# A change to a kernel

A Trainium2 kernel in Tile. Each change is traced through the code before it is run; then its result is given, and at the end why.

## The inputs

From the reference program:

~~~python
D_MODEL = 1024
BATCH = 1
SEQ = 512
DEPTH = 2
MEM_LEN = 256
HEAD_DIM = 64
N_SB_HEADS = 8
N_FOX_HEADS = 8
N_MEM_HEADS = 4
MEM_HEAD_DIM = 128
SB_W = N_SB_HEADS * HEAD_DIM
FOX_W = N_FOX_HEADS * HEAD_DIM
MEM_W = N_MEM_HEADS * MEM_HEAD_DIM
N_BRANCH = 3
IN_W = 3 * SB_W + 3 * FOX_W + N_FOX_HEADS + MEM_W
D_FF = ((8 * D_MODEL // 3 + 127) // 128) * 128
Q_BLOCK = 128
RMS_EPS = 1e-6
kernel_name = 'hybrid_sb_fox_mem_macaron'
_drawn_inputs = setup_inputs
def setup_inputs(seed: int = 0) -> dict:
    key = jax.random.key(seed)
    ks = jax.random.split(key, 32)
    L = DEPTH
    def w(k, shape, fan_in):
        return jax.random.normal(k, shape, jnp.float32) * (fan_in ** -0.5)
    def gain(k, shape):
        return 1.0 + 0.05 * jax.random.normal(k, shape, jnp.float32)
    return {
        'x': jax.random.normal(ks[0], (BATCH, SEQ, D_MODEL), jnp.float32),
        'mem': jax.random.normal(ks[1], (BATCH, MEM_LEN, D_MODEL), jnp.float32),
        'ffn1_pre_g': gain(ks[2], (L, D_MODEL)),
        'ffn1_post_g': gain(ks[3], (L, D_MODEL)),
        'ffn1_w_gate': w(ks[4], (L, D_MODEL, D_FF), D_MODEL),
        'ffn1_w_up': w(ks[5], (L, D_MODEL, D_FF), D_MODEL),
        'ffn1_w_down': w(ks[6], (L, D_FF, D_MODEL), D_FF),
        'mix_pre_g': gain(ks[7], (L, D_MODEL)),
        'mix_post_g': gain(ks[8], (L, D_MODEL)),
        'w_in': w(ks[9], (L, D_MODEL, IN_W), D_MODEL),
        'b_forget': 2.0 + 0.5 * jax.random.normal(ks[10], (L, N_FOX_HEADS), jnp.float32),
        'mem_norm_g': gain(ks[11], (D_MODEL,)),
        'w_mem_kv': w(ks[12], (L, D_MODEL, 2 * MEM_W), D_MODEL),
        'w_gate': w(ks[13], (L, D_MODEL, N_BRANCH * D_MODEL), D_MODEL),
        'b_gate': 0.02 * jax.random.normal(ks[14], (L, N_BRANCH * D_MODEL), jnp.float32),
        'w_br_sb': w(ks[15], (L, SB_W, D_MODEL), SB_W),
        'w_br_fox': w(ks[16], (L, FOX_W, D_MODEL), FOX_W),
        'w_br_mem': w(ks[17], (L, MEM_W, D_MODEL), MEM_W),
        'w_out': w(ks[18], (L, D_MODEL, D_MODEL), D_MODEL),
        'ffn2_pre_g': gain(ks[19], (L, D_MODEL)),
        'ffn2_post_g': gain(ks[20], (L, D_MODEL)),
        'ffn2_w_gate': w(ks[21], (L, D_MODEL, D_FF), D_MODEL),
        'ffn2_w_up': w(ks[22], (L, D_MODEL, D_FF), D_MODEL),
        'ffn2_w_down': w(ks[23], (L, D_FF, D_MODEL), D_FF),
    }
def setup_inputs(seed=0):
    import zlib
    import numpy as np
    out = dict(_drawn_inputs(seed))
    spreads = {}
    factors = {'mem_norm_g': 5.854, 'b_gate': 7.169}
    for name, (base, spread) in spreads.items():
        noise = np.random.default_rng([zlib.crc32(name.encode()), seed]).standard_normal(out[name].shape)
        drawn = base * np.exp(spread * noise) if base else spread * noise
        out[name] = __import__('jax').numpy.asarray(drawn.astype(out[name].dtype))
    for name, factor in factors.items():
        out[name] = (out[name] * factor).astype(out[name].dtype)
    return out
~~~

## The kernel

This version passes the check below. Parts that the changes do not touch are left out, as marked.

~~~python
import math
from contextlib import ExitStack
import concourse.bass as bass
import concourse.tile as tile
from concourse import mybir
from concourse.masks import make_identity
from concourse._compat import with_exitstack
F32 = mybir.dt.float32
F32R = mybir.dt.float32r
BF16 = mybir.dt.bfloat16
AF = mybir.ActivationFunctionType
ALU = mybir.AluOpType
AX = mybir.AxisListType
PSUM = bass.MemoryType.PSUM
P = 128
EPS = 1e-6
@with_exitstack
def kernel_body(
    ctx: ExitStack,
    tc: tile.TileContext,
    x: bass.AP,
    mem: bass.AP,
# ... lines 23 to 45 left out
):
    nc = tc.nc
    _, S, D = x.shape
    M = mem.shape[1]
    L = w_in.shape[0]
    NT = S // P
    ND = D // P
    MT = M // P
    HD = 64
    NP = 4
    NH = 8
    HEAD_ROWS = ((slice(0, HD), slice(HD, P), 0), (slice(HD, P), slice(0, HD), 1))
    NMH = 4
    FF_CHUNKS = (6, 8, 8)
    TRI = (0, 512, 896, 1152)
    TRIW = 1408
    QLO = (0, 128, 256, 256)
    cst = ctx.enter_context(tc.tile_pool(name="cst", bufs=1))
    sb = ctx.enter_context(tc.tile_pool(name="sb", bufs=1))
    ps = ctx.enter_context(tc.tile_pool(name="ps", bufs=1, space=PSUM))
    nc.scalar.preload_act_table_set("natural_log_exp_and_others")
    ident = cst.tile([P, P], F32, name="ident")
    make_identity(nc, ident)
    ident16 = cst.tile([P, P], BF16, name="ident16")
    mean_w = cst.tile([P, P], F32, name="mean_w")
    nc.vector.memset(mean_w[:], 1.0 / D)
    eps_t = cst.tile([P, 1], F32, name="eps_t")
    nc.vector.memset(eps_t[:], EPS)
    one_t = cst.tile([P, 1], F32, name="one_t")
    nc.vector.memset(one_t[:], 1.0)
    negones = cst.tile([P, P], F32R, name="negones")
    negtri = cst.tile([P, P], F32R, name="negtri")
    causal16 = cst.tile([P, P], BF16, name="causal16")
    strict16 = cst.tile([P, P], BF16, name="strict16")
    sel = cst.tile([104, NH], F32R, name="sel")
    def tmp(name):
        return sb.tile([P, S], F32, tag="f32t", bufs=5, name=name)
    BUFS = {"u": 4, "v": 6, "q": 2, "k": 2, "o": 8, "tri": 2, "raw": 2, "rs": 1, "wh": 4, "wl": 4, "f": 4}
    def stile(shape, tag, name, dt=F32R):
        return sb.tile(shape, dt, tag=tag, bufs=BUFS[tag], name=name)
    def blk(tag, name):
        return stile([P, 2, S], tag, name)
    def pbank(tag, name):
        return ps.tile([P, S], F32, tag=tag, bufs=4, name=name)
    gain_srcs = (ffn1_pre_g, ffn1_post_g, mix_pre_g, mix_post_g, ffn2_pre_g, ffn2_post_g)
    LD = L * ND
    gains = cst.tile([P, 6, L, ND], F32, name="gains")
    memg = cst.tile([P, ND], F32, name="memg")
    nbgate = cst.tile([P, L, 3 * ND], F32, name="nbgate")
    bfor = cst.tile([104, L], F32, name="bfor")
    vec0 = cst.tile([LD, P], F32, name="vec0")
    nc.sync.dma_start(vec0[:], gain_srcs[0].rearrange("l (d p) -> (l d) p", p=P))
    def first_gain():
        pt = pbank("z", "vec0_t")
        nc.tensor.transpose(pt[:, 0:LD], vec0[:], ident[0:LD, 0:LD])
        nc.scalar.copy(gains[:, 0].rearrange("p l d -> p (l d)"), pt[:, 0:LD])
# ... lines 102 to 117 left out
    def more_constants():
        nc.vector.tensor_copy(ident16[:], ident[:])
        t0 = tmp("c0")
        nc.vector.memset(t0[:, :P], -1.0)
        nc.vector.tensor_copy(negones[:], t0[:, :P])
        nc.gpsimd.affine_select(out=t0[:, P:2 * P], in_=t0[:, :P], pattern=[[-1, P]], compare_op=ALU.is_ge,
                                fill=0.0, base=0, channel_multiplier=1)
        nc.vector.tensor_copy(negtri[:], t0[:, P:2 * P])
        nc.vector.memset(t0[:, 2 * P:3 * P], 0.0)
        nc.gpsimd.affine_select(out=t0[:, 3 * P:], in_=t0[:, 2 * P:3 * P], pattern=[[-1, P]], compare_op=ALU.is_ge,
                                fill=-1e30, base=0, channel_multiplier=1)
        nc.vector.tensor_copy(causal16[:], t0[:, 3 * P:])
        nc.gpsimd.affine_select(out=t0[:, 3 * P:], in_=t0[:, 2 * P:3 * P], pattern=[[1, P]], compare_op=ALU.is_gt,
                                fill=-1e30, base=0, channel_multiplier=-1)
        nc.vector.tensor_copy(strict16[:], t0[:, 3 * P:])
        t1 = tmp("c1")
        nc.vector.memset(t1[:104, :8], 0.0)
        for c in (0, 32, 64, 96):
            nc.vector.tensor_scalar(t1[c:c + 8, :8], ident[c:c + 8, c:c + 8], -1.0, None, ALU.mult)
        nc.vector.tensor_copy(sel[:], t1[:104, :8])
        nc.vector.memset(bfor[:], 0.0)
        with nc.allow_non_contiguous_dma(reason="small vectors"):
            for c in (0, 32, 64, 96):
                nc.gpsimd.dma_start(bfor[c:c + 8, :], b_forget.rearrange("l h -> h l"))
    HALVES = (slice(0, S // 2), slice(S // 2, S))
    FULL = slice(0, S)
    def halves_of(c):
        return [h for h in HALVES if c.start <= h.start < c.stop]
    def split(h_ap, l_ap, src, scale=None):
        if scale is None:
            nc.scalar.copy(h_ap, src)
            nc.vector.tensor_tensor(l_ap, src, h_ap.bitcast(F32), ALU.subtract)
        else:
            nc.scalar.activation(h_ap, src, AF.Copy, scale=scale)
            nc.vector.scalar_tensor_tensor(l_ap, src, scale, h_ap.bitcast(F32), ALU.mult, ALU.subtract)
    def log1p_exp(t, z, bias=0.0):
        nc.scalar.activation(t, z, AF.Exp, bias=bias)
        nc.vector.tensor_scalar(t, t, 2.0 ** 62, None, ALU.min)
        nc.scalar.activation(t, t, AF.Ln, bias=one_t[:t.shape[0]])
    def sigmoid_neg(t, z, bias):
        log1p_exp(t, z, bias=bias)
        nc.vector.scalar_tensor_tensor(t, z, bias, t, ALU.add, ALU.max)
        nc.scalar.activation(t, t, AF.Exp, scale=-1.0)
    def mm3(pt, lh, ll, rh, rl, start, stop, free=False):
        nc.tensor.matmul(pt, lh, rh, start=start, stop=False, skip_group_check=free)
        nc.tensor.matmul(pt, lh, rl, start=False, stop=False, skip_group_check=free)
        nc.tensor.matmul(pt, ll, rh, start=False, stop=stop, skip_group_check=free)
    def gemm(pt, units, m, act, ks=None):
        last = sum(un.nk for un in units) - 1
        for un in units:
            for k in range(un.nk):
                kk = un.k0 + k
                if ks is not None and kk not in ks:
                    continue
                c = slice(m * P, (m + 1) * P)
                ah, al = act(kk)
                mm3(pt, un.h[:, k, c], un.l[:, k, c], ah, al, kk == 0, kk == last)
                yield 3 * pt.shape[1] * PE_US
    def pair_act(ts):
        return lambda k, c=FULL: (ts[k // 2][:, k % 2, 0, c], ts[k // 2][:, k % 2, 1, c])
    def list_act(ts):
        return lambda k, c=FULL: (ts[k][:, 0, c], ts[k][:, 1, c])
    PE_US = 1 / 2370.0
    class Unit:
        def __init__(self, src, k0, nk, c0, ncol, name, scale=None):
            self.src, self.k0, self.nk, self.c0, self.ncol, self.name, self.scale = src, k0, nk, c0, ncol, name, scale
            self.h = None
        def load(self):
            if self.h is not None:
                return
            shape = [P, self.nk, self.ncol]
            raw = stile(shape, "raw", "raw_" + self.name, F32)
            nc.sync.dma_start(raw[:], self.src[self.k0 * P:(self.k0 + self.nk) * P, self.c0:self.c0 + self.ncol]
                              .rearrange("(k p) c -> p k c", p=P))
            self.h = stile(shape, "wh", "wh_" + self.name)
            self.l = stile(shape, "wl", "wl_" + self.name)
            split(self.h[:], self.l[:], raw[:], scale=self.scale)
    def wpair(src, ktiles, c0, name, scale=None):
        return [Unit(src, k, min(4, ktiles - k), c0, 256, f"{name}_{k}", scale) for k in range(0, ktiles, 4)]
    class Queue:
        AHEAD = 4
        def __init__(self):
            self.jobs, self.at, self.gen, self.hold = [], 0, None, False
        def add(self, units, run):
            self.jobs.append((units, run))
            return len(self.jobs)
        def step(self, limit):
            while True:
                if self.gen is None:
                    if self.at >= limit:
                        return None
                    for un in self.jobs[self.at][0]:
                        un.load()
                    if not self.hold:
                        self.load_ahead()
                    self.gen = self.jobs[self.at][1]()
                for us_ in self.gen:
                    return us_
                self.gen = None
                self.at += 1
        def load_ahead(self):
            ahead, i = 0, self.at + 1
            while i < len(self.jobs) and ahead < self.AHEAD:
                for un in self.jobs[i][0]:
                    un.load()
                    ahead += 1
                i += 1
            self.hold = False
        def until(self, n):
            while self.step(n) is not None:
                pass
        def weave(self, chain, limit):
            t = 0.0
            for kind, us_ in chain:
                if kind == "pe":
                    t += us_
                    continue
                if kind == "load":
                    self.load_ahead()
                    continue
                ready = t + us_
                while t < ready:
                    dt = self.step(limit)
                    t = ready if dt is None else t + dt
    Q = Queue()
    def newton_rstd(r, nt, ms):
        nc.scalar.activation(r, ms, AF.Ln, bias=eps_t[:])
        nc.scalar.activation(r, r, AF.Exp, scale=-0.5)
        nc.vector.scalar_tensor_tensor(nt, ms, EPS, r, ALU.add, ALU.mult)
        nc.vector.scalar_tensor_tensor(nt, nt, -0.5, r, ALU.mult, ALU.mult)
        nc.vector.scalar_tensor_tensor(r, nt, 1.5, r, ALU.add, ALU.mult)
    class Norm:
        def __init__(self, name, tag=None):
            self.name, self.last = name, {}
            self.acc = stile([P, S], tag, "acc_" + name, F32) if tag else tmp("acc_" + name)
        def square(self, d, src, c):
            if d == 0:
                nc.scalar.square(self.acc[:, c], src)
                return
            sq = tmp(f"sq_{self.name}_{d}_{c.start}")
            nc.scalar.square(sq[:, c], src)
            self.accumulate(d, sq[:, c], c)
        def square2(self, i, src, c):
            n = c.stop - c.start
            sq = tmp(f"sq_{self.name}_{i}_{c.start}")
            s2 = sq[:, :2 * n].rearrange("p (e q) -> p e q", e=2)
            nc.scalar.square(s2, src)
            if i == 0:
                nc.gpsimd.tensor_tensor(self.acc[:, c], s2[:, 0], s2[:, 1], ALU.add)
            else:
                for e in range(2):
                    self.accumulate(2 * i + e, s2[:, e], c)
        def accumulate(self, d, sq, c):
            if d == ND - 1:
                self.last[c.start] = sq
            else:
                nc.gpsimd.tensor_tensor(self.acc[:, c], self.acc[:, c], sq, ALU.add)
        def rstd(self, c):
            pt = pbank("z", f"ms_{self.name}_{c.start}")
            nc.tensor.matmul(pt[:, c], mean_w[:], self.acc[:, c], start=True, stop=False)
            nc.tensor.matmul(pt[:, c], mean_w[:], self.last[c.start], start=False, stop=True)
            r = self.acc[:, c]
            newton_rstd(r, tmp(f"nt_{self.name}_{c.start}")[:, c], pt[:, c])
            return r.unsqueeze(1).broadcast_to([P, 2, c.stop - c.start])
    hT = []
    hsave = nc.dram_tensor("hsave", (ND // 2, P, 2, S), F32, kind="Internal").ap()
    def new_h(name):
        hT[:] = [stile([P, 2, S], "o", f"h{name}_{i}", F32) for i in range(ND // 2)]
    def new_f(name):
        return [stile([P, 2, S], "f", f"{name}_{i}", F32) for i in range(ND // 2)]
    class Sub:
        def __init__(self, name, g_post, g_pre, deferred=False):
            self.name, self.g_post, self.g_pre, self.deferred = name, g_post, g_pre, deferred
            self.us, self.turned = [], {}
        def begin(self):
            self.fs, self.nrm = new_f("f" + self.name), Norm("f" + self.name)
        def gained(self, d, c):
            f = self.fs[d // 2][:, d % 2]
            for h in halves_of(c):
                self.nrm.square(d, f[:, h], h)
            nc.scalar.activation(f[:, c], f[:, c], AF.Copy, scale=self.g_post[:, d:d + 1])
        def alloc(self):
            if not self.us:
                self.nxt = Norm("h" + self.name, "rs" if self.deferred else None)
                self.us = [stile([P, 2, 2, S], "u", f"us_{self.name}_{i}") for i in range(ND // 2)]
        def pre_h(self, i, c):
            for e in range(2):
                nc.scalar.activation(self.us[i][:, e, 0, c], hT[i][:, e, c], AF.Copy,
                                     scale=self.g_pre[:, 2 * i + e:2 * i + e + 1])
        def pre_l(self, i, c):
            for e in range(2):
                nc.vector.scalar_tensor_tensor(self.us[i][:, e, 1, c], hT[i][:, e, c],
                                               self.g_pre[:, 2 * i + e:2 * i + e + 1],
                                               self.us[i][:, e, 0, c].bitcast(F32), ALU.mult, ALU.subtract)
        def residual(self, c):
            r = self.nrm.rstd(c)
            for i in range(ND // 2):
                f, h = self.fs[i][:, :, c], hT[i][:, :, c]
                nc.vector.tensor_tensor(f, f, r, ALU.mult)
                nc.vector.tensor_tensor(h, h, f, ALU.add)
                if self.deferred:
                    self.pre_h(i, c)
                    if i > 0:
                        self.pre_l(i - 1, c)
                else:
                    self.nxt.square2(i, h, c)
                    for e in range(2):
                        nc.scalar.activation(f[:, e], h[:, e], AF.Copy, scale=self.g_pre[:, 2 * i + e:2 * i + e + 1])
            if self.deferred:
                self.pre_l(ND // 2 - 1, c)
                for i in range(ND // 2):
                    self.nxt.square2(i, hT[i][:, :, c], c)
        def normed(self, c):
            r = self.nxt.rstd(c)
            for i in range(ND // 2):
                f = self.fs[i][:, :, c]
                nc.vector.tensor_tensor(f, f, r, ALU.mult)
                split(self.us[i][:, :, 0, c], self.us[i][:, :, 1, c], f)
        def token_h(self):
            self.hs = [stile([P, D], "v", f"hs{t}", F32) for t in range(NT)]
            for t in range(NT):
                for hf in range(2):
                    self.turn(hT, t, hf)
                    (nc.scalar.copy if hf else nc.vector.tensor_copy)(self.hs[t][:, hf * S:(hf + 1) * S], self.turned.pop((t, hf))[:])
                    yield 0.45
        def turn(self, src, t, hf):
            pt = self.turned[t, hf] = pbank("z", f"tt{t}_{hf}")
            for e in range(4):
                nc.tensor.transpose(pt[:, e * P:(e + 1) * P], src[2 * hf + e // 2][:, e % 2, t * P:(t + 1) * P], ident[:])
        def finish(self, c):
            tiles = range(c.start // P, c.stop // P)
            yield ("wait", W_RSTD)
            if c == HALVES[0]:
                for t in tiles:
                    self.turn(self.fs, t, 0)
            n = len(tiles)
            pt = pbank("z", f"ms_out{c.start}")
            for i, t in enumerate(tiles):
                for k, sq in enumerate((self.nrm.acc[:, c], self.nrm.last[c.start])):
                    nc.tensor.matmul(pt[:, i:i + 1], sq[:, i * P:(i + 1) * P], mean_w[:, 0:1],
                                     start=(i == 0 and k == 0), stop=(i == n - 1 and k == 1))
            st = sb.tile([P, 2 * n], F32, tag="st4", bufs=4, name=f"rst{c.start}")
            r, nt = st[:, :n], st[:, n:]
            newton_rstd(r, nt, pt[:, :n])
            for hf in range(2):
                for t in tiles:
                    if (t, hf) not in self.turned:
                        self.turn(self.fs, t, hf)
            yield ("pe", 1.5)
            for hf in range(2):
                for i, t in enumerate(tiles):
                    o = self.hs[t][:, hf * S:(hf + 1) * S]
                    nc.vector.scalar_tensor_tensor(o, self.turned.pop((t, hf))[:], r[:, i:i + 1], o, ALU.mult, ALU.add)
                    nc.sync.dma_start(out[0, t * P:(t + 1) * P, hf * S:(hf + 1) * S], o)
            if c == HALVES[0]:
                yield ("wait", 5.0)
                for t in range(c.stop // P, NT):
                    self.turn(self.fs, t, 0)
                yield ("pe", 0.9)
        def factors(self):
            yield ("wait", W_DF0)
            self.nxt.rstd(HALVES[0])
            yield ("pe", 0.9)
            yield ("wait", W_DF1)
            self.nxt.rstd(HALVES[1])
            yield ("pe", 0.9)
        def chain(self, c):
            self.alloc()
            Q.hold = True
            yield ("wait", W_RSTD)
            self.residual(c)
            yield ("load", 0)
            yield ("pe", 0.9)
            if self.deferred:
                if c == HALVES[0]:
                    yield ("wait", W_DF)
                else:
                    yield from self.factors()
                return
            yield ("wait", W_RES)
            self.normed(c)
            yield ("pe", 0.9)
            yield ("wait", W_U)
    W_DF, W_DF0, W_DF1 = 9.0, 4.0, 12.0
    W_RSTD, W_RES, W_U = 2.0, 8.0, 2.5
    def ffn(l, src, wg, wu, wd, dst, name, aside=None):
        hid, st = {}, {}
        tags = ["q"] * 2 + ["k"] * 2 + ["o"] * 4 + ["v"] * 2
        act = lambda k, c=FULL: pair_act(src.us)(k, c)
        def hidden(f, pg, pu):
            s, r = tmp(f"s{name}_{f}"), src.nxt.acc
            nc.vector.tensor_tensor(s[:], pg[:], r[:], ALU.mult)
            nc.scalar.activation(s[:], s[:], AF.Silu)
            nc.vector.tensor_tensor(s[:], pu[:], s[:], ALU.mult)
            nc.gpsimd.tensor_tensor(s[:], s[:], r[:], ALU.mult)
            hid[f] = blk(tags[f % len(tags)], f"hid{name}_{f}")
            split(hid[f][:, 0], hid[f][:, 1], s[:])
            if f == sum(FF_CHUNKS) - 1:
                tc.keep_in_program_order(nc.scalar.preload_act_table_set("natural_log_exp_and_others"))
        def halved(f, ug, uu, half):
            if half == 0:
                st["p"] = [pbank("mm", f"p{x}{name}_{f + m}") for x in "gu" for m in range(2)]
            c = HALVES[half]
            for i, pt in enumerate(st["p"]):
                yield from gemm(pt[:, c], (ug, uu)[i // 2], i % 2, lambda k: act(k, c))
            if half == 1:
                for m in range(2):
                    hidden(f + m, st["p"][m], st["p"][2 + m])
        def gates(f, ug):
            st[f] = [pbank("mm", f"pg{name}_{f + m}") for m in range(2)]
            for m in range(2):
                yield from gemm(st[f][m][:], ug, m, act)
        def ups(f, uu):
            for m in range(2):
                pu = pbank("mm", f"pu{name}_{f + m}")
                yield from gemm(pu[:], uu, m, act)
                hidden(f + m, st[f][m], pu)
        def down_out(ci, d, pt, c):
            if ci == 0 and d == 0:
                dst.begin()
            f = dst.fs[d // 2][:, d % 2, c]
            if ci == 0:
                nc.scalar.copy(f, pt[:, c])
            else:
                nc.vector.tensor_tensor(f, f, pt[:, c], ALU.add)
            if ci == len(FF_CHUNKS) - 1:
                dst.gained(d, c)
        f0, marks = 0, {}
        for ci, nch in enumerate(FF_CHUNKS):
            for f in range(f0, f0 + nch, 2):
                ug = wpair(wg[l], ND, f * P, f"g{name}_{f}")
                uu = wpair(wu[l], ND, f * P, f"u{name}_{f}")
                if f == 0:
                    marks["first_a"] = Q.add(ug + uu, lambda ug=ug, uu=uu: halved(0, ug, uu, 0))
                    marks["first_b"] = Q.add([], lambda ug=ug, uu=uu: halved(0, ug, uu, 1))
                else:
                    Q.add(ug, lambda f=f, ug=ug: gates(f, ug))
                    Q.add(uu, lambda f=f, uu=uu: ups(f, uu))
            if ci == 0 and name == "a0":
                Q.add([], vectors)
            if aside is not None and ci == len(FF_CHUNKS) - 1:
                Q.add([], aside)
            hact = lambda k, c=FULL, f0=f0: (hid[f0 + k][:, 0, c], hid[f0 + k][:, 1, c])
            down(wd[l, f0 * P:(f0 + nch) * P], nch, hact, lambda d, pt, c, ci=ci: down_out(ci, d, pt, c),
                 f"d{name}_{ci}", marks if ci == len(FF_CHUNKS) - 1 else None)
            f0 += nch
        return marks
    def down(w, ktiles, act, emit, name, marks=None, slow_k=None):
        st = {}
        def group(dp, un):
            for m in range(2):
                d = 2 * dp + m
                pt = pbank("mm", f"p{name}_{d}")
                yield from gemm(pt[:], un, m, act)
                emit(d, pt, FULL)
        def late(uns, half):
            if half == 0:
                st["p"] = [pbank("mm", f"p{name}_{ND // 2 + i}") for i in range(4)]
            c = HALVES[half]
            for i, pt in enumerate(st["p"]):
                yield from gemm(pt[:, c], uns[i // 2], i % 2, lambda k: act(k, c))
                emit(ND // 2 + i, pt, c)
        def slow(uns):
            pts = [pbank("mm", f"p{name}_{i}") for i in range(4)]
            for ks in (range(slow_k), range(slow_k, ktiles)):
                for i, pt in enumerate(pts):
                    yield from gemm(pt[:], uns[i // 2], i % 2, act, ks)
                    if ks.stop == ktiles:
                        emit(i, pt, FULL)
        uns = [wpair(w, ktiles, dp * 256, f"{name}_{dp}") for dp in range(ND // 2)]
        if slow_k is not None:
            Q.add(uns[0] + uns[1], lambda: slow(uns[:2]))
        for dp in range(2 if slow_k is not None else 0, 2 if marks is not None else ND // 2):
            Q.add(uns[dp], lambda dp=dp: group(dp, uns[dp]))
        if marks is not None:
            marks["late_a"] = Q.add(uns[2] + uns[3], lambda: late(uns[2:], 0))
            marks["late_b"] = Q.add([], lambda: late(uns[2:], 1))
    mem_rstd = cst.tile([P, MT, 2], F32, name="mem_rstd")
    def mem_norm(l, mn):
        mn[:] = [stile([P, ND, M], "tri", f"mn{l}_{i}") for i in range(2)]
        raws = []
        for t in range(MT):
            raw = stile([P, D], "v", f"mraw{l}_{t}", F32)
            nc.sync.dma_start(raw[:], mem[0, t * P:(t + 1) * P, :])
            if l == 0:
                ss = mem_rstd[:, t]
                nc.scalar.activation(mn[t][:, 0:D // M], raw[:].rearrange("p (a b) -> p a b", b=M), AF.Square,
                                     accum_out=ss[:, 0:1])
                nc.vector.tensor_scalar(ss[:, 0:1], ss[:, 0:1], 1.0 / D, EPS, ALU.mult, ALU.add)
                nc.scalar.activation(ss[:, 1:2], ss[:, 0:1], AF.Ln)
                nc.scalar.activation(ss[:, 1:2], ss[:, 1:2], AF.Exp, scale=-0.5)
                nc.vector.tensor_scalar(ss[:, 0:1], ss[:, 0:1], ss[:, 1:2], None, ALU.mult)
                nc.vector.tensor_scalar(ss[:, 0:1], ss[:, 0:1], ss[:, 1:2], None, ALU.mult)
                nc.vector.tensor_scalar(ss[:, 0:1], ss[:, 0:1], -0.5, 1.5, ALU.mult, ALU.add)
                nc.vector.tensor_scalar(ss[:, 1:2], ss[:, 1:2], ss[:, 0:1], None, ALU.mult)
            nc.vector.tensor_scalar(raw[:], raw[:], mem_rstd[:, t, 1:2], None, ALU.mult)
            raws.append(raw)
        yield 0.0
        for i in range(ND // 2):
            pt = pbank("z", f"mt{l}_{i}")
            for j in range(2):
                for t in range(MT):
                    nc.tensor.transpose(pt[:, j * M + t * P:j * M + (t + 1) * P],
                                        raws[t][:, (2 * i + j) * P:(2 * i + j + 1) * P], ident[:])
            for j in range(2):
                d = 2 * i + j
                src = pt[:, j * M:(j + 1) * M]
                nc.scalar.activation(mn[0][:, d], src, AF.Copy, scale=memg[:, d:d + 1])
                nc.vector.scalar_tensor_tensor(mn[1][:, d], src, memg[:, d:d + 1],
                                               mn[0][:, d].bitcast(F32), ALU.mult, ALU.subtract)
            yield 0.45
    def mem_kv(l, mn, ks, vs):
        mact = lambda k: (mn[0][:, k], mn[1][:, k])
        def keys(c, un):
            kt = stile([P, 2, 2, M], "v", f"mk{l}_{c}")
            for m in range(2):
                pt = pbank("mm", f"pmk{l}_{c}_{m}")
                yield from gemm(pt[:, :M], un, m, mact)
                split(kt[:, 0, m], kt[:, 1, m], pt[:, :M])
            ks.append(kt)
        def values(c, un):
            vt = stile([P, 2, MT, 256], "v", f"mv{l}_{c}")
            pt = yield from vproj(un, mact, range(MT), f"pmv{l}_{c}")
            split(vt[:, 0].rearrange("p t c -> p (t c)"), vt[:, 1].rearrange("p t c -> p (t c)"), pt[:])
            vs.append(vt)
        for c in range(2):
            un = wpair(w_mem_kv[l], ND, c * 256, f"mk{l}_{c}")
            Q.add(un, lambda c=c, un=un: keys(c, un))
        for c in range(2):
            un = wpair(w_mem_kv[l], ND, 512 + c * 256, f"mv{l}_{c}")
            last = Q.add(un, lambda c=c, un=un: values(c, un))
        return last
# ... lines 550 to 563 left out
    def tri_tile(name):
        t = stile([P, 2, TRIW], "tri", name)
        nc.gpsimd.memset(t[:, :, TRI[3]:TRI[3] + P].bitcast(F32), 0.0)
        return t
    def attend(pv, j, vts, pj, tri, ot, name):
        r, rl, _ = HEAD_ROWS[j]
        for kt in range(NT):
            lo = QLO[kt]
            v = vts[kt // 2][:, 2 * (kt % 2) + pj, 2 * j:2 * j + 2, :].rearrange("p e c -> p (e c)")
            for part in range(2):
                nc.tensor.matmul(pv[:, lo:], v, tri[:, part, TRI[kt]:TRI[kt] + S - lo], start=(kt == 0 and part == 0),
                                 stop=(kt == NT - 1 and part == 1), skip_group_check=True)
        s = tmp("s" + name)
        nc.scalar.copy(s[r], pv[rl])
        nc.vector.tensor_tensor(s[r], pv[r], s[r], ALU.add)
        split(ot[r, 0], ot[r, 1], s[r])
    def stick_head(q, k, vts, pj, j, ot, name):
# ... lines 581 to 603 left out
        yield ("pe", 1.5)
        yield ("wait", W_SB0)
        wt = tri_tile("w" + name)
        for kt in order:
# ... lines 608 to 623 left out
        yield ("pe", 2.0)
        yield ("wait", W_SB1)
        attend(pbank("mm", "pv" + name), j, vts, pj, wt, ot, name)
        yield ("pe", 1.2)
    def fox_head(q, k, vts, pj, j, hd, cs, ot, name):
# ... lines 629 to 631 left out
        for i in range(NT):
# ... lines 633 to 640 left out
            st = sb.tile([P, 2], F32, tag="st", bufs=8, name=f"st{name}_{i}")
# ... lines 642 to 647 left out
        yield ("pe", 2.6)
        yield ("wait", W_FX0)
        tri = tri_tile("pt" + name)
        for kt in range(NT):
# ... lines 652 to 657 left out
        yield ("pe", 1.1)
        yield ("wait", W_FX1)
        attend(pbank("mm", "pv" + name), j, vts, pj, tri, ot, name)
        yield ("pe", 1.2)
    def mem_head(q, ks, vs, hd, ot, name):
        scale = P ** -0.5
        pts = []
        for i2 in range(NT // 2):
# ... lines 666 to 672 left out
            st = sb.tile([P, 4], F32, tag="st4", bufs=4, name=f"st{name}_{i2}")
            p = tmp(f"p{name}_{i2}")
            nc.vector.tensor_reduce(st[:, 0:2], pz[:].rearrange("p (e m) -> p e m", e=2), AX.X, ALU.max, negate=True)
            nc.vector.tensor_scalar(st[:, 0:2], st[:, 0:2], scale, None, ALU.mult)
            for e in range(2):
                c = slice(e * M, (e + 1) * M)
                nc.scalar.activation(p[:, c], pz[:, c], AF.Exp, bias=st[:, e:e + 1], scale=scale,
                                     accum_out=st[:, 2 + e:3 + e])
            nc.vector.reciprocal(st[:, 2:4], st[:, 2:4])
# ... lines 682 to 684 left out
            pts.append(p)
        yield ("pe", 1.3)
        yield ("wait", W_MM0)
        tri = stile([P, 2, TRIW], "tri", "pt" + name)
        for kt in range(MT):
            pt = pbank("z", f"pt{name}_{kt}")
# ... lines 691 to 693 left out
            c = slice(kt * S, (kt + 1) * S)
            split(tri[:, 0, c], tri[:, 1, c], pt[:])
        yield ("pe", 0.9)
        yield ("wait", W_MM1)
        pv = pbank("mm", "pv" + name)
        for kt in range(MT):
            c = slice(kt * S, (kt + 1) * S)
            vc = slice((hd % 2) * P, (hd % 2 + 1) * P)
            v = vs[hd // 2]
            mm3(pv[:], v[:, 0, kt, vc], v[:, 1, kt, vc], tri[:, 0, c], tri[:, 1, c], kt == 0, kt == MT - 1)
        split(ot[:, 0], ot[:, 1], pv[:])
        yield ("pe", 1.3)
    W_SB0, W_SB1 = 7.0, 7.0
    W_FX0, W_FX1 = 6.0, 5.0
    W_MM0, W_MM1 = 4.0, 3.5
    def forget_cumsum(l, act, holder):
        raw = sb.tile([P, ND, NH], F32, tag="wfr", bufs=1, name=f"wfr{l}")
        with nc.allow_non_contiguous_dma(reason="eight columns"):
            nc.sync.dma_start(raw[:], w_in[l, :, 3072:3080].rearrange("(k p) c -> p k c", p=P))
        wf = [stile([P, ND, 104], "v", f"wf{l}_{i}") for i in range(2)]
        for i in range(2):
            nc.vector.memset(wf[i][:].bitcast(F32), 0.0)
        for c in (0, 32, 64, 96):
            split(wf[0][:, :, c:c + 8], wf[1][:, :, c:c + 8], raw[:])
        pt = pbank("mm", f"pfl{l}")
        for k in range(ND):
            mm3(pt[:104], wf[0][:, k], wf[1][:, k], *act(k), k == 0, k == ND - 1)
            yield 3 * S * PE_US
        a, b = tmp(f"fa{l}"), tmp(f"fb{l}")
        nc.vector.tensor_scalar(b[:104], pt[:104], bfor[:, l:l + 1], -1.0, ALU.add, ALU.mult)
        log1p_exp(a[:104], b[:104])
        nc.vector.tensor_tensor(a[:104], b[:104], a[:104], ALU.max)
        nc.vector.tensor_tensor_scan(b[:104], one_t[:104].broadcast_to([104, S]), a[:104], 0.0, ALU.mult, ALU.subtract)
        cs = sb.tile([104, S], F32R, tag="cs", bufs=1, name=f"cs{l}")
        nc.vector.tensor_copy(cs[:], b[:104])
        for c in (32, 96):
            nc.vector.tensor_tensor(cs[c:c + 8], b[c:c + 8], cs[c:c + 8].bitcast(F32), ALU.subtract)
        holder["cs"] = cs
    def mixing(l, src, ks, vs, dst):
        act = lambda k, c=FULL: pair_act(src.us)(k, c)
        st, marks = {}, {}
        def q_mem(uns, half):
            if half == 0:
                st["p"] = [pbank("mm", f"pqm{l}_{i}") for i in range(NMH)]
            c = HALVES[half]
            for i, pt in enumerate(st["p"]):
                yield from gemm(pt[:, c], uns[i // 2], i % 2, lambda k: act(k, c))
            if half == 1:
                st["qm"] = [blk("qk"[i % 2], f"qm{l}_{i}") for i in range(NMH)]
                for i in range(NMH):
                    split(st["qm"][i][:, 0], st["qm"][i][:, 1], st["p"][i][:])
        def v_half(br, c, un):
            for i in range(NT // 2):
                vt = stile([P, 4, 4, HD], "v", f"v{l}_{br}_{c}_{i}")
                st.setdefault(("v", br, c), []).append(vt)
                pt = yield from vproj(un, act, (2 * i, 2 * i + 1), f"pv{l}_{br}_{c}_{i}")
                split(vt[:, :, 0:4:3, :], vt[:, :, 1:3, :], pt[:].rearrange("p (a e c) -> p a e c", a=4, e=2))
        def proj(key, un, scale):
            nm = f"{key[0]}{l}_{key[1]}_{key[2]}"
            pt = pbank("mm", "p" + nm)
            yield from gemm(pt[:], [un], 0, act)
            if key[0] == "q":
                t = st[key] = blk("q", nm)
                for r, ro, j in HEAD_ROWS:
                    split(t[r, j], t[ro, j], pt[r], scale=scale)
            else:
                t = st[key] = stile([P, 3, S], "k", nm)
# ... lines 761 to 763 left out
        def project(br, p):
            base = br * 1536
            if p % 2 == 0:
                un = wpair(w_in[l], ND, base + 1024 + p * P, f"v{l}_{br}_{p}")
                Q.add(un, lambda: v_half(br, p // 2, un))
            for x, off, scale in (("q", 0, 0.125), ("k", 512, None)):
                un1 = Unit(w_in[l], 0, ND, base + off + p * P, P, f"{x}{l}_{br}_{p}")
                marks[br, p] = Q.add([un1], lambda x=x, un1=un1, scale=scale: proj((x, br, p), un1, scale))
# ... lines 772 to 810 left out
        def out_emit(d, pt, c):
            if d == 0:
                dst.begin()
                new_h(f"m{l}")
                for i in range(ND // 2):
                    nc.sync.dma_start(hT[i][:], hsave[i])
            nc.scalar.copy(dst.fs[d // 2][:, d % 2, c], pt[:, c])
            dst.gained(d, c)
        down(w_out[l], ND, lambda k, c=FULL: list_act(st["ms"])(k, c), out_emit, f"wo{l}", marks, slow_k=6)
        def run():
# ... lines 821 to 824 left out
            def mems():
                gens = [mem_head(st["qm"][i], ks, vs, i, st["o", 2][i], f"m{l}_{i}") for i in range(NMH)]
                def part(g):
                    for kind, us_ in g:
                        yield (kind, us_)
                        if kind == "wait":
                            return
                yield from part(gens[0])
                for i in range(NMH):
                    if i + 1 < NMH:
                        yield from ((k_, u_) for k_, u_ in part(gens[i + 1]) if k_ == "pe")
                    yield from gens[i]
            Q.weave(mems(), marks[0, 0])
            for br in range(2):
                st["o", br] = [blk("o", f"o{l}_{br}_{p}") for p in range(NP)]
                for p in range(NP):
                    Q.until(marks[br, p])
                    q, k = st.pop(("q", br, p)), st.pop(("k", br, p))
                    vt = st["v", br, p // 2]
                    for j in range(2):
                        nm = f"{'sf'[br]}{l}_{p}_{j}"
                        ot = st["o", br][p]
                        if br == 0:
                            head = stick_head(q, k, vt, p % 2, j, ot, nm)
                        else:
                            head = fox_head(q, k, vt, p % 2, j, 2 * p + j, st["cs"], ot, nm)
                        Q.weave(head, marks["m", br, p])
                Q.until(marks["m", br, NP - 1])
        marks["run"] = run
        return marks
    LAYERS = range(L)
    kvs = [([], []) for _ in LAYERS]
    subs = [Sub("x", None, gains[:, 0, 0], True)]
    for l in LAYERS:
        subs.append(Sub(f"a{l}", gains[:, 1, l], gains[:, 2, l]))
        subs.append(Sub(f"b{l}", gains[:, 3, l], gains[:, 4, l], True))
        subs.append(Sub(f"c{l}", gains[:, 5, l], gains[:, 0, l + 1] if l < L - 1 else None, l < L - 1))
    def start(sub, half):
        c = HALVES[half]
        for t in range(2 * half, 2 * half + 2):
            ts_ = slice(t * P, (t + 1) * P)
            for hf in range(2):
                pt = pbank("z", f"xt{t}_{hf}")
                for e in range(4):
                    d = 4 * hf + e
                    nc.tensor.transpose(pt[:, e * P:(e + 1) * P], xraw[t][:, d * P:(d + 1) * P], ident[:])
                for i in range(2):
                    nc.vector.tensor_copy(hT[2 * hf + i][:, :, ts_],
                                          pt[:, i * 256:(i + 1) * 256].rearrange("p (e q) -> p e q", e=2))
            yield ("pe", 0.9)
        if half == 0:
            first_gain()
        for i in range(ND // 2):
            sub.pre_h(i, c)
            sub.pre_l(i, c)
        for i in range(ND // 2):
            sub.nxt.square2(i, hT[i][:, :, c], c)
        if half == 1:
            yield from sub.factors()
    def boundary(sub, before, now, after):
        Q.until(before["late_a"])
        Q.weave(sub.chain(HALVES[0]), now)
        Q.until(before["late_b"])
        Q.weave(sub.chain(HALVES[1]), after)
    new_h("x")
    subs[0].alloc()
    xraw = [stile([P, D], "v", f"xraw{t}", F32) for t in range(NT)]
    mc = None
    for l in LAYERS:
        i, mn = 3 * l, []
        ma = ffn(l, subs[i], ffn1_w_gate, ffn1_w_up, ffn1_w_down, subs[i + 1], f"a{l}",
                 lambda l=l, mn=mn: mem_norm(l, mn))
        kv_end = mem_kv(l, mn, *kvs[l])
        mb = mixing(l, subs[i + 1], *kvs[l], subs[i + 2])
        if l == 0:
            for half in range(2):
                for t in range(2 * half, 2 * half + 2):
                    nc.sync.dma_start(xraw[t][:], x[0, t * P:(t + 1) * P, :])
                for un in Q.jobs[0][0][2 * half:2 * half + 2]:
                    un.load()
                Q.weave(start(subs[0], half), ma["first_b"])
            more_constants()
        else:
            boundary(subs[i], mc, mc["late_b"], ma["first_b"])
        boundary(subs[i + 1], ma, kv_end, mb["first_a"])
        mb["run"]()
        mc = ffn(l, subs[i + 2], ffn2_w_gate, ffn2_w_up, ffn2_w_down, subs[i + 3], f"c{l}",
                 subs[i + 3].token_h if l == L - 1 else None)
        boundary(subs[i + 2], mb, mb["late_b"], mc["first_b"])
    Q.until(mc["late_a"])
    Q.weave(subs[-1].finish(HALVES[0]), mc["late_b"])
    Q.until(mc["late_b"])
    for step in subs[-1].finish(HALVES[1]):
        pass
_INS = ['x', 'mem', 'ffn1_pre_g', 'ffn1_post_g', 'ffn1_w_gate', 'ffn1_w_up', 'ffn1_w_down',
        'mix_pre_g', 'mix_post_g', 'w_in', 'b_forget', 'mem_norm_g', 'w_mem_kv', 'w_gate', 'b_gate',
        'w_br_sb', 'w_br_fox', 'w_br_mem', 'w_out',
        'ffn2_pre_g', 'ffn2_post_g', 'ffn2_w_gate', 'ffn2_w_up', 'ffn2_w_down']
def kernel(**inputs):
    import numpy as _np
    import concourse.bacc as _bacc
    from concourse.bass_utils import run_bass_kernel_spmd as _run
    nc = _bacc.Bacc("TRN2", target_bir_lowering=False, num_devices=1)
    arrays, args = {}, []
    for name in _INS:
        a = _np.ascontiguousarray(inputs[name])
        arrays[f"in_{name}_dram"] = a
        args.append(nc.dram_tensor(f"in_{name}_dram", a.shape, mybir.dt.from_np(a.dtype), kind="ExternalInput").ap())
    args.append(nc.dram_tensor("out_0_dram", (1, 512, 1024), F32, kind="ExternalOutput").ap())
    with tile.TileContext(nc) as tc:
        kernel_body(tc, *args)
    r = _run(nc, [arrays], core_ids=[0])
    return r.results[0]["out_0_dram"]
~~~

## The check

Each version is built for the chip and then run in the instruction-level simulator with its race detector on. The run must end, and the outputs must be finite and agree with the reference within bounds. A version can fail by a data race, a semaphore race, a deadlock, NaN or inf, wrong values, a read of memory that it has not written, or a refusal by the build. The simulator fills memory that was never written with NaN and refuses most reads of bytes that still belong to an earlier tile. Tile gives a tile its slot at its first write; tiles of one tag take their slots in the order in which the code first writes them, while other ready work may be reordered; a deadlock over slots is found when the kernel is built.

## Change 1, to the kernel above

~~~diff
--- before.py
+++ after.py
@@ -180,6 +180,7 @@
     PE_US = 1 / 2370.0
     class Unit:
         def __init__(self, src, k0, nk, c0, ncol, name, scale=None):
+            self.tags = ("wh", "wl")
             self.src, self.k0, self.nk, self.c0, self.ncol, self.name, self.scale = src, k0, nk, c0, ncol, name, scale
             self.h = None
         def load(self):
@@ -189,9 +190,13 @@
             raw = stile(shape, "raw", "raw_" + self.name, F32)
             nc.sync.dma_start(raw[:], self.src[self.k0 * P:(self.k0 + self.nk) * P, self.c0:self.c0 + self.ncol]
                               .rearrange("(k p) c -> p k c", p=P))
-            self.h = stile(shape, "wh", "wh_" + self.name)
-            self.l = stile(shape, "wl", "wl_" + self.name)
-            split(self.h[:], self.l[:], raw[:], scale=self.scale)
+            if isinstance(self.tags, str):
+                both = stile([P, 2] + shape[1:], self.tags, "w_" + self.name)
+                self.h, self.l = both[:, 0], both[:, 1]
+            else:
+                self.h = stile(shape, self.tags[0], "wh_" + self.name)[:]
+                self.l = stile(shape, self.tags[1], "wl_" + self.name)[:]
+            split(self.h, self.l, raw[:], scale=self.scale)
     def wpair(src, ktiles, c0, name, scale=None):
         return [Unit(src, k, min(4, ktiles - k), c0, 256, f"{name}_{k}", scale) for k in range(0, ktiles, 4)]
     class Queue:
@@ -215,9 +220,9 @@
                     return us_
                 self.gen = None
                 self.at += 1
-        def load_ahead(self):
+        def load_ahead(self, n=AHEAD):
             ahead, i = 0, self.at + 1
-            while i < len(self.jobs) and ahead < self.AHEAD:
+            while i < len(self.jobs) and ahead < n:
                 for un in self.jobs[i][0]:
                     un.load()
                     ahead += 1
@@ -226,14 +231,17 @@
         def until(self, n):
             while self.step(n) is not None:
                 pass
-        def weave(self, chain, limit):
+        def weave(self, chain, limit, later=None):
             t = 0.0
             for kind, us_ in chain:
                 if kind == "pe":
                     t += us_
                     continue
+                if kind == "open":
+                    limit = later
+                    continue
                 if kind == "load":
-                    self.load_ahead()
+                    self.load_ahead(us_)
                     continue
                 ready = t + us_
                 while t < ready:
@@ -311,6 +319,11 @@
                                                self.us[i][:, e, 0, c].bitcast(F32), ALU.mult, ALU.subtract)
         def residual(self, c):
             r = self.nrm.rstd(c)
+            yield ("pe", 0.9)
+            yield ("wait", W_R0)
+            if not self.deferred and c == HALVES[1]:
+                self.nxt.rstd(HALVES[0])
+                yield ("pe", 0.9)
             for i in range(ND // 2):
                 f, h = self.fs[i][:, :, c], hT[i][:, :, c]
                 nc.vector.tensor_tensor(f, f, r, ALU.mult)
@@ -319,20 +332,23 @@
                     self.pre_h(i, c)
                     if i > 0:
                         self.pre_l(i - 1, c)
+                        self.nxt.square2(i - 1, hT[i - 1][:, :, c], c)
                 else:
                     self.nxt.square2(i, h, c)
                     for e in range(2):
                         nc.scalar.activation(f[:, e], h[:, e], AF.Copy, scale=self.g_pre[:, 2 * i + e:2 * i + e + 1])
+                yield ("wait", W_PAIR)
             if self.deferred:
-                self.pre_l(ND // 2 - 1, c)
-                for i in range(ND // 2):
-                    self.nxt.square2(i, hT[i][:, :, c], c)
+                i = ND // 2 - 1
+                self.pre_l(i, c)
+                self.nxt.square2(i, hT[i][:, :, c], c)
         def normed(self, c):
-            r = self.nxt.rstd(c)
+            r = self.nxt.acc[:, c].unsqueeze(1).broadcast_to([P, 2, c.stop - c.start])
             for i in range(ND // 2):
                 f = self.fs[i][:, :, c]
                 nc.vector.tensor_tensor(f, f, r, ALU.mult)
                 split(self.us[i][:, :, 0, c], self.us[i][:, :, 1, c], f)
+                yield ("wait", W_NPAIR)
         def token_h(self):
             self.hs = [stile([P, D], "v", f"hs{t}", F32) for t in range(NT)]
             for t in range(NT):
@@ -385,22 +401,25 @@
             self.alloc()
             Q.hold = True
             yield ("wait", W_RSTD)
-            self.residual(c)
-            yield ("load", 0)
-            yield ("pe", 0.9)
-            if self.deferred:
-                if c == HALVES[0]:
-                    yield ("wait", W_DF)
-                else:
-                    yield from self.factors()
-                return
-            yield ("wait", W_RES)
-            self.normed(c)
-            yield ("pe", 0.9)
-            yield ("wait", W_U)
-    W_DF, W_DF0, W_DF1 = 9.0, 4.0, 12.0
-    W_RSTD, W_RES, W_U = 2.0, 8.0, 2.5
-    def ffn(l, src, wg, wu, wd, dst, name, aside=None):
+            yield from self.residual(c)
+            if c == HALVES[0]:
+                yield ("load", 4)
+            elif self.deferred:
+                yield ("open", 0)
+                yield from self.factors()
+                yield ("load", 2)
+            else:
+                yield from self.normed(HALVES[0])
+                yield ("load", 4)
+                yield ("wait", W_RES)
+                self.nxt.rstd(HALVES[1])
+                yield ("pe", 0.9)
+                yield ("wait", W_N0)
+                yield from self.normed(HALVES[1])
+    W_DF0, W_DF1 = 0.0, 4.0
+    W_R0, W_PAIR, W_N0, W_NPAIR = 4.0, 1.6, 1.5, 1.3
+    W_RSTD, W_RES = 2.0, 2.0
+    def ffn(l, src, wg, wu, wd, dst, name, spare, aside=None):
         hid, st = {}, {}
         tags = ["q"] * 2 + ["k"] * 2 + ["o"] * 4 + ["v"] * 2
         act = lambda k, c=FULL: pair_act(src.us)(k, c)
@@ -448,6 +467,9 @@
                 ug = wpair(wg[l], ND, f * P, f"g{name}_{f}")
                 uu = wpair(wu[l], ND, f * P, f"u{name}_{f}")
                 if f == 0:
+                    marks["early"] = ug + uu
+                    for un, place in zip(ug + uu, ("tri", "tri", (spare, spare), (spare, spare))):
+                        un.tags = place
                     marks["first_a"] = Q.add(ug + uu, lambda ug=ug, uu=uu: halved(0, ug, uu, 0))
                     marks["first_b"] = Q.add([], lambda ug=ug, uu=uu: halved(0, ug, uu, 1))
                 else:
@@ -712,7 +734,7 @@
             nc.sync.dma_start(raw[:], w_in[l, :, 3072:3080].rearrange("(k p) c -> p k c", p=P))
         wf = [stile([P, ND, 104], "v", f"wf{l}_{i}") for i in range(2)]
         for i in range(2):
-            nc.vector.memset(wf[i][:].bitcast(F32), 0.0)
+            nc.gpsimd.memset(wf[i][:].bitcast(F32), 0.0)
         for c in (0, 32, 64, 96):
             split(wf[0][:, :, c:c + 8], wf[1][:, :, c:c + 8], raw[:])
         pt = pbank("mm", f"pfl{l}")
@@ -880,37 +902,41 @@
         for i in range(ND // 2):
             sub.nxt.square2(i, hT[i][:, :, c], c)
         if half == 1:
+            yield ("open", 0)
             yield from sub.factors()
-    def boundary(sub, before, now, after):
+    def boundary(sub, before, after, later=None, early=()):
+        Q.until(before["late_a"] - 1)
+        for un in early:
+            un.load()
         Q.until(before["late_a"])
-        Q.weave(sub.chain(HALVES[0]), now)
+        Q.weave(sub.chain(HALVES[0]), before["late_b"])
         Q.until(before["late_b"])
-        Q.weave(sub.chain(HALVES[1]), after)
+        Q.weave(sub.chain(HALVES[1]), after, later)
     new_h("x")
     subs[0].alloc()
     xraw = [stile([P, D], "v", f"xraw{t}", F32) for t in range(NT)]
     mc = None
     for l in LAYERS:
         i, mn = 3 * l, []
-        ma = ffn(l, subs[i], ffn1_w_gate, ffn1_w_up, ffn1_w_down, subs[i + 1], f"a{l}",
+        ma = ffn(l, subs[i], ffn1_w_gate, ffn1_w_up, ffn1_w_down, subs[i + 1], f"a{l}", "v",
                  lambda l=l, mn=mn: mem_norm(l, mn))
         kv_end = mem_kv(l, mn, *kvs[l])
         mb = mixing(l, subs[i + 1], *kvs[l], subs[i + 2])
         if l == 0:
-            for half in range(2):
+            for half, limit in enumerate((0, ma["first_a"])):
                 for t in range(2 * half, 2 * half + 2):
                     nc.sync.dma_start(xraw[t][:], x[0, t * P:(t + 1) * P, :])
                 for un in Q.jobs[0][0][2 * half:2 * half + 2]:
                     un.load()
-                Q.weave(start(subs[0], half), ma["first_b"])
+                Q.weave(start(subs[0], half), limit, ma["first_b"])
             more_constants()
         else:
-            boundary(subs[i], mc, mc["late_b"], ma["first_b"])
-        boundary(subs[i + 1], ma, kv_end, mb["first_a"])
+            boundary(subs[i], mc, ma["first_a"], ma["first_b"], ma["early"])
+        boundary(subs[i + 1], ma, kv_end)
         mb["run"]()
-        mc = ffn(l, subs[i + 2], ffn2_w_gate, ffn2_w_up, ffn2_w_down, subs[i + 3], f"c{l}",
+        mc = ffn(l, subs[i + 2], ffn2_w_gate, ffn2_w_up, ffn2_w_down, subs[i + 3], f"c{l}", "o",
                  subs[i + 3].token_h if l == L - 1 else None)
-        boundary(subs[i + 2], mb, mb["late_b"], mc["first_b"])
+        boundary(subs[i + 2], mb, mc["first_a"], mc["first_b"], mc["early"])
     Q.until(mc["late_a"])
     Q.weave(subs[-1].finish(HALVES[0]), mc["late_b"])
     Q.until(mc["late_b"])
~~~

### Trace

1. The diff, hunk by hunk.
- `Unit.__init__`: adds `self.tags`, default ("wh", "wl").
- `Unit.load`: a string tag gives one [P, 2, nk, ncol] tile; a pair gives two tiles of those tags.
- `load_ahead(n)`, `weave(later)`: the look-ahead count comes from the chain; "open" raises the limit.
- `residual` becomes a generator; a non-deferred sub computes `nxt.rstd(HALVES[0])` inside half 1; the deferred `square2` moves into the loop.
- `normed` reads `nxt.acc` directly.
- `chain`: new order and new waits.
- `ffn`: the f == 0 units go to "tri", "tri", (spare, spare) twice; spare is "v" for ffn1 and "o" for ffn2.
- `forget_cumsum`: the memset of `wf` (SBUF, "v") moves to GpSimd.
- `start`, `boundary`, main loop: early loads and new limits.

2. Slot sizes. An early "tri" tile is [P, 2, 4, 256] F32R = 8192 B, under the 2·1408·4 = 11264 B of `tri_tile`. "v" and "o" tiles are [P, 4, 256] = 4096 B, equal to [P, D] and [P, 2, S]. No tag grows.

3. Start, tag "v" (6 slots). Writes in order: xraw0, xraw1, xraw2, xraw3, then uu0.h, uu0.l, uu1.h, uu1.l. uu1.h needs a seventh slot. xraw0 is read only by the half 0 transposes, traced before with limit 0, and these need no "v" slot. The slot frees.
With limit `first_a`, half 1 yields only "pe" until "open". `W_DF0 = 0.0` gives `ready = t`, so no step runs and both first-job halves start after all of `pre_h`/`pre_l`. At `W_DF1`, `halved(0)` starts; 4.0 µs covers about 13 steps of 3·256/2370 = 0.32 µs out of 32. `hidden` therefore comes after `nxt.rstd(HALVES[1])` and reads a finished `src.nxt.acc`.

4. Non-deferred boundary `boundary(subs[i + 1], ma, kv_end)`. Half 0: `residual` writes `nxt.acc[:, c]`, and `accumulate` keeps `self.last[0] = sq`, a "f32t" tile. Its reader, `nxt.rstd(HALVES[0])`, now comes in half 1. `normed(HALVES[0])` follows that call, and `normed(HALVES[1])` follows `self.nxt.rstd(HALVES[1])`. `rstd` leaves r in `acc[:, c]`, so values are right. No "open" is yielded here, so `later=None` is never taken.

5. Can "f32t" (5 slots) run out there? Long-lived tiles:
- `nrm.acc` (`Norm("f"+name)`, tmp), read as r through half 1's loop.
- `nxt.acc`, a tmp because the sub is not deferred, live until `normed(HALVES[1])`.
- `nxt.last[0]`, now live from half 0's i = 3 until inside half 1.
- `nrm.last[0]`, freed at `nrm.rstd(HALVES[0])`.
- `nrm.last[256]`, written at d = 7 of `late` half 1.

Time budget of half 0's chain: 2.0 + 0.9 + 4.0 + 4·1.6 = 13.3 µs, of which 12.4 µs is waiting. `late` half 1 is 4 banks × 8 k × 0.324 = 10.4 µs. Each emit runs after 8 steps (2.6 µs). W_RSTD runs 7 steps, W_R0 about 13 (total 20, emits d4 and d5), i = 0 brings 25 (d6), i = 1 30, and i = 2 passes 32 (d7). So `nrm.last[256]` is written before `square2(3)` of half 0.
At `square2(3)`: live are nrm.acc, nxt.acc, nrm.last[256], plus the new sq = 4. Transient squares free after their GpSimd add.

6. Half 1. W_RSTD steps into the mem_kv jobs; `keys` and `values` take "v", "mm", "wh", "wl" and no printed tmp (`vproj` is left out). `nrm.rstd(HALVES[1])` takes `nt` as the fifth tile: nrm.acc, nxt.acc, nrm.last[256], nxt.last[0], nt. It fits, and two tiles then free. `nxt.rstd(HALVES[0])` takes its own `nt`: 4 live. "f32t" suffices.

7. Weight slots at that boundary. `yield ("load", 4)` after half 0: `late_b` has finished inside the chain, so `self.at` is past it and points at keys(0); `load_ahead` starts at `at + 1` and loads keys(1) and values(0), 4 units. `step` returned None at the limit before loading keys(0). The two keys(0) units are therefore first written after these four. "wh" has 4 slots: the late units are released, and keys(1) and values(0) fill all four. keys(0)'s `split` then needs a fifth slot.

8. Is `at` really past `late_b`? `late_b = Q.add(...)` returns `len(self.jobs)`, so its job index is `late_b − 1`, and `step(limit)` increments `at` once the generator ends. More precisely, t overshoots and carries: t ≥ 2.0 after 7 steps is 2.27; plus 0.9 gives 3.17; ready 7.17 takes 13 steps (20, t = 7.38). Each 1.6 wait takes 5 steps (1.62): 25, 30, then i = 2 yields steps 31 and 32, and the next call runs `emit(7)`, ends the generator, sets `at = late_b`, and returns None. So `at` equals the index of keys(0), added directly after by `mem_kv`. `i = self.at + 1` skips it.
In the passing version this chain's limit was `kv_end`, and ("load", 0) came after only 2.0 µs, while `late_b` was current, so `at + 1` was keys(0).

9. Following the cycle. Write order in "wh": keys(1) ×2, values(0) ×2, then keys(0) ×2 at the first `step` of half 1 (`for un in self.jobs[self.at][0]: un.load()`). keys(0).h waits for a release, which needs keys(1)'s matmuls to finish. Those write `pmk_1_*` in "mm", first written after `pmk_0_*` in code order, and tiles of one tag are first written in the order the code writes them. `pmk_0_0`'s first write is `matmul(pt, un.h[:, 0, c], ...)` of keys(0), which needs the missing slot. values(0) runs later still, through `vproj`, whose bank line is left out; keys(1) alone is certain to be blocked by printed lines, and `vt` in "v" follows `kt` in write order but does not hold its weights.
The names "pmv" and the budget of "z" do not settle the tag. If values(0) accumulates in "mm", it is held behind `pmk_0_0` as well and no "wh" slot ever frees. If it used "z", `pmv_0` could run, freeing two slots. Every printed projection (`gemm` callers, `proj`, `keys`, `pfl`) takes "mm".

10. The same skip at the deferred boundaries: after half 0, `at` is at or before `first_a`'s job, whose units are already loaded early in "tri" and spare tags. `load_ahead(4)` fills "wh" with gates(2) and ups(2), consumed in order. That closes. For `mb`'s late job ktiles is 8, the same count.

11. Early "o" loads: 4 tiles plus the four `hT` tiles written by `out_emit` make 8; the other "o" users in `merge` are left out. Early "tri": the last head's tile is released before. Early "v" for layer 1: `hid` indices 8, 9, 18, 19 hold "v"; 18 and 19 are live, plus 4 = 6.

12. GpSimd memset: `wf` is SBUF, legal for that engine, and the later `split` writes are ordered by tracked write-after-write dependencies.

13. Weighing. Values and operands close. The strongest finding is the out-of-order weight load at the first non-deferred boundary: four "wh"/"wl" slots are taken by keys(1) and values(0) before keys(0), whose "mm" bank must be written first. It arises from trace order, so it holds on every schedule and would be found at build. The residual doubt is the bank tag of values(0). The forecast is a slot deadlock.

Verdict before the run: it deadlocks (chance of passing: 17 in 100).

### Result

The version passed the check.

## Why change 1 passed

A near version read memory that it had not written, or went out of bounds:

~~~text
RuntimeError: Attempt to read data for sbuf tensor us_b0_3_7950 (id: 889) accessed memory that's potentially conflicting with
  - us_a0_3_2775 (line 85, id: 329)
~~~

From that version to this one:

~~~diff
--- before.py
+++ after.py
@@ -232,9 +232,12 @@
             while self.step(n) is not None:
                 pass
-        def weave(self, chain, limit):
+        def weave(self, chain, limit, later=None):
             t = 0.0
             for kind, us_ in chain:
                 if kind == "pe":
                     t += us_
+                    continue
+                if kind == "open":
+                    limit = later
                     continue
                 if kind == "load":
@@ -403,4 +406,5 @@
                 yield ("load", 4)
             elif self.deferred:
+                yield ("open", 0)
                 yield from self.factors()
                 yield ("load", 2)
@@ -899,6 +903,7 @@
             sub.nxt.square2(i, hT[i][:, :, c], c)
         if half == 1:
+            yield ("open", 0)
             yield from sub.factors()
-    def boundary(sub, before, after, early=()):
+    def boundary(sub, before, after, later=None, early=()):
         Q.until(before["late_a"] - 1)
         for un in early:
@@ -907,5 +912,5 @@
         Q.weave(sub.chain(HALVES[0]), before["late_b"])
         Q.until(before["late_b"])
-        Q.weave(sub.chain(HALVES[1]), after)
+        Q.weave(sub.chain(HALVES[1]), after, later)
     new_h("x")
     subs[0].alloc()
@@ -919,18 +924,18 @@
         mb = mixing(l, subs[i + 1], *kvs[l], subs[i + 2])
         if l == 0:
-            for half in range(2):
+            for half, limit in enumerate((0, ma["first_a"])):
                 for t in range(2 * half, 2 * half + 2):
                     nc.sync.dma_start(xraw[t][:], x[0, t * P:(t + 1) * P, :])
                 for un in Q.jobs[0][0][2 * half:2 * half + 2]:
                     un.load()
-                Q.weave(start(subs[0], half), ma["first_b"])
+                Q.weave(start(subs[0], half), limit, ma["first_b"])
             more_constants()
         else:
-            boundary(subs[i], mc, ma["first_b"], ma["early"])
+            boundary(subs[i], mc, ma["first_a"], ma["first_b"], ma["early"])
         boundary(subs[i + 1], ma, kv_end)
         mb["run"]()
         mc = ffn(l, subs[i + 2], ffn2_w_gate, ffn2_w_up, ffn2_w_down, subs[i + 3], f"c{l}", "o",
                  subs[i + 3].token_h if l == L - 1 else None)
-        boundary(subs[i + 2], mb, mc["first_b"], mc["early"])
+        boundary(subs[i + 2], mb, mc["first_a"], mc["first_b"], mc["early"])
     Q.until(mc["late_a"])
     Q.weave(subs[-1].finish(HALVES[0]), mc["late_b"])
~~~

The weak place is half 1 of a deferred boundary. `residual` now yields inside its loop, so queue jobs are traced between the writes of `us`. The rule comes from the code and the check: a read traced before its write can meet bytes of the slot's earlier tile, and the simulator refuses most such reads.

In the near version the limit was `mc["first_b"]`. At 3·256/2370 = 0.324 µs a step, the waits 2.0, 4.0 and 4 × 1.6 give 7 + 13 + 20 = 40 steps (a hand count, not run). `halved(0, ug, uu, 0)` takes 32. Steps 33 to 40 run k = 0..7 of half 1. At k = 6, `mm3` reads the low part of `us[3]`, which `self.pre_l(i, c)` writes only after the loop. That matches the message: `us_b0_3` is read while it conflicts with `us_a0_3`, likely the earlier holder of that "u" slot.

This version passes `mc["first_a"]` as the limit, so the queue stops at step 32. `yield ("open", 0)` sets `limit = later` only after `residual` has ended. The wait of 4.0 in `factors` then runs 13 of 32 steps, so `hidden` still follows both `rstd` calls.

In the original kernel `residual` had no yields, so only W_RSTD's 7 steps preceded those writes.

On a chip. No chip run of this version is shown, and a pass in the simulator leaves that open.

The trace in hindsight. Step 7 went wrong: "The two keys(0) units are therefore first written after these four." It assumed keys(0) was still unloaded and looked only at the chain's `("load", 4)`.

`step` also has `if not self.hold: self.load_ahead()`. `Q.until(before["late_a"])` starts the `late` half 0 job before `chain` sets `Q.hold = True`, and every earlier hold was cleared by a `load_ahead`. That call passes the unit-less `late_b` job and loads keys(0) and keys(1), 4 units. The later `("load", 4)` adds only values(0), so "wh" is written in the order of use.

Step 8's count (`at` at keys(0) after 32 steps) is right, but skipping that job is harmless. Its contrast with the earlier version is beside the point. The cycle of steps 9 and 13 does not exist.

No step counted the half 1 chain of a deferred boundary against `pre_l`. Step 10 checked only weight slots there.

To carry over. When a change adds yields inside a producer loop that is woven with a job queue, count the queue steps under the limit and check that no job reads a tile part before its write is traced. Before claiming an out-of-order load, list every caller of the look-ahead and the state of its hold flag at each job start.
